# A change to a kernel

A Trainium2 kernel in raw Bass. Each change is traced through the code before it is run; then its result is given, and at the end why.

## The inputs

From the reference program:

~~~python
D_MODEL = 2048
BATCH = 1
SEQ = 256
DEPTH = 2
N_MIXERS = 2
N_RET_LAYERS = (DEPTH + 1) // 2
N_POOL_LAYERS = DEPTH // 2
EPS = 1e-6
N_RET_HEADS = 8
RET_QK_DIM = D_MODEL
RET_V_DIM = 2 * D_MODEL
RET_HEAD_QK = RET_QK_DIM // N_RET_HEADS
RET_HEAD_V = RET_V_DIM // N_RET_HEADS
RET_GATE_DIM = RET_V_DIM
RET_IN_COLS = 2 * RET_QK_DIM + RET_V_DIM + RET_GATE_DIM
RET_CHUNK = 128
ROPE_BASE = 10000.0
POOL_WIDTH = 2 * D_MODEL
POOL_WINDOWS = (2, 4, 8, 16)
POOL_GROUPS = len(POOL_WINDOWS)
POOL_GROUP_DIM = POOL_WIDTH // POOL_GROUPS
DEPTH_2 = 1
CHUNK = 64
PLE_DIM = 256
DN_HEADS = 16
DN_HEAD_DIM = 128
DN_WIDTH = DN_HEADS * DN_HEAD_DIM
SHORT_CONV = 4
CONV_CH = D_MODEL
CONV_KERNEL = 31
N_BRANCHES = 2
IN_SIZES = (3 * DN_WIDTH,
            DN_WIDTH,
            DN_HEADS,
            DN_HEADS,
            2 * CONV_CH,
            CONV_CH,
            N_BRANCHES * D_MODEL)
IN_COLS = sum(IN_SIZES)
_drawn_inputs = setup_inputs
def setup_inputs(seed=0):
    out = dict(first_inputs(seed))
    for name, value in second_inputs(seed + 1).items():
        if name != "x":
            out[name + "_2"] = value
    return out
def setup_inputs(seed=0):
    import zlib
    import numpy as np
    out = dict(_drawn_inputs(seed))
    spreads = {}
    factors = {'pool_b_grp': 8.0, 'b_gate_2': 8.0, 'b_dw_2': 3.751, 'ln_g_2': 2.978, 'ln_b_2': 8.0}
    for name, (base, spread) in spreads.items():
        noise = np.random.default_rng([zlib.crc32(name.encode()), seed]).standard_normal(out[name].shape)
        drawn = base * np.exp(spread * noise) if base else spread * noise
        out[name] = __import__('jax').numpy.asarray(drawn.astype(out[name].dtype))
    for name, factor in factors.items():
        out[name] = (out[name] * factor).astype(out[name].dtype)
    return out
~~~

## The kernel

This version passes the check below. Parts that the changes do not touch are left out, as marked.

~~~python
from contextlib import ExitStack
import concourse.bass as bass
import numpy as np
from concourse import mybir
F32 = mybir.dt.float32
F32R = mybir.dt.float32r
ALU = mybir.AluOpType
ACT = mybir.ActivationFunctionType
AX = mybir.AxisListType
P = 128
SEQ = 256
NT = SEQ // P
# ... lines 13 to 15 left out
QT = NB // P
# ... lines 17 to 33 left out
LV = 33
# ... lines 35 to 40 left out
D_PER, D_N = 4 * K16, 4
# ... lines 42 to 50 left out
G_AT = D_AT + D_PER * D_N
# ... lines 52 to 68 left out
T_N1, T_R, T_N2, T_P, T_N3, T_D, T_Y, T_X3 = 0, 4, 12, 16, 24, 28, 32, 36
M_N1, M_N2, M_FN, M_N3, M_POST, M_PLE = range(6)
def build(nc, dram):
    with ExitStack() as outer:
        sem_of = {}
        def sem(name):
            if name not in sem_of:
                sem_of[name] = outer.enter_context(nc.semaphore(name))
            return sem_of[name]
        def sb(stack, name, shape, dt=F32):
            return stack.enter_context(nc.sbuf_tensor(name, shape, dt))
        raw = sb(outer, "raw", [P, RING, KPC, NB])
        whi = sb(outer, "whi", [P, RING, KPC, NB], F32R)
        wlo = sb(outer, "wlo", [P, RING, KPC, NB], F32R)
        H = sb(outer, "H", [P, NT, DM])
        aH = sb(outer, "aH", [P, 16, SEQ], F32R)
        aL = sb(outer, "aL", [P, 16, SEQ], F32R)
        cols = sb(outer, "cols", [P, C_END])
        con = sb(outer, "con", [P, 4, P])
        ident, ones, upper, maskneg = (con[:, n, :] for n in range(4))
        part = sb(outer, "part", [P, 6, NT, 4])
        ssq = sb(outer, "ssq", [P, 6, NT])
        ms = sb(outer, "ms", [P, 6, NT])
# ... lines 92 to 98 stand in the diff
        with ExitStack() as s:
            XS = sb(s, "XS", [P, NT, DM])
        with ExitStack() as s:
            oH = sb(s, "oH", [P, 32, SEQ], F32R)
            oL = sb(s, "oL", [P, 32, SEQ], F32R)
            with ExitStack() as r:
                dmask = sb(r, "dmask", [P, RET_HEADS, 3 * P])
                rot = sb(r, "rot", [P, 2, NT, HALF])
                with ExitStack() as b:
                    sTL = sb(b, "sTL", [P, 3 * P], F32R)
                roped = sb(r, "roped", [P, NT, 2, 2, HALF])
                rt = sb(r, "rt", [P, 2, NT, 2, HALF])
                sT = rt[:].rearrange("p a t h n -> p (a t h n)")[:, 0:3 * P]
                qkT = sb(r, "qkT", [P, 2, 2, SEQ])
                vH = sb(r, "vH", [P, NT, NB], F32R)
                vL = sb(r, "vL", [P, NT, NB], F32R)
                zR = sb(r, "zR", [P, NT, NB])
                sTH = sb(r, "sTH", [P, 3 * P], F32R)
                oR = sb(r, "oR", [P, NT, NB])
                bst = sb(r, "bst", [P, NT, 6])
                mv = sb(r, "mv", [P, NT, 2])
                rvar = sb(r, "rvar", [P, NT])
                rrs = sb(r, "rrs", [P, NT])
# ... lines 122 to 135 left out
        with ExitStack() as s:
            oaH = sb(s, "oaH", [P, 16, SEQ], F32R)
            oaL = sb(s, "oaL", [P, 16, SEQ], F32R)
            with ExitStack() as r:
# ... lines 140 to 154 left out
                fold = sb(r, "fold", [P, 2 * DN_HEADS])
                cumT = sb(r, "cumT", [2 * DN_HEADS, P])
                xi = sb(r, "xi", [P, ROWS, BLK])
                xt = sb(r, "xt", [P, ROWS * BLK])
                with ExitStack() as b:
                    wbr = sb(b, "wbr", [P, 16, 32])
                    wbp = sb(b, "wbp", [P, 16, P], F32R)
                    bT = sb(b, "bT", [P, SEQ])
                    dtb = sb(b, "dtb", [P, DN_HEADS])
                    alog = sb(b, "alog", [P, DN_HEADS])
                    ea = sb(b, "ea", [P, DN_HEADS])
                    ad = sb(b, "ad", [P, NT, DN_HEADS])
                    sp1 = sb(b, "sp1", [P, NT, DN_HEADS])
                    sp2 = sb(b, "sp2", [P, NT, DN_HEADS])
                iU = sb(r, "iU", [P, NT, HG, P])
                vn = sb(r, "vn", [P, NT, HG, P])
                st = sb(r, "st", [P, HG, P])
                iT = sb(r, "iT", [P, NT, HG, P])
                ke = sb(r, "ke", [P, HG, P])
                sqn = sb(r, "sqn", [P, 2, NT, HG])
                se = sb(r, "se", [P, NT, HG])
                rse = sb(r, "rse", [P, NT, HG])
# ... lines 177 to 182 stand in the diff
            with ExitStack() as r:
                uT = sb(r, "uT", [P, 16, SEQ])
                zbT = sb(r, "zbT", [P, 16, SEQ])
                up = sb(r, "up", [P, QT, LONG - 1 + SEQ])
                wdw = sb(r, "wdw", [P, 16 * LONG])
                bg = sb(r, "bg", [P, NB])
                mx = sb(r, "mx", [P, NT, DM])
                sg = sb(r, "sg", [P, NT, NB])
                sg1 = sb(r, "sg1", [P, NT, NB])
                yl = sb(r, "yl", [P, QT, SEQ])
                yl2 = yl[:].rearrange("p (t x) n -> p t (x n)", t=NT)
                wl = sb(r, "wl", [P, QT * LONG])
                mean = sb(r, "mean", [P, SEQ])
                rln = sb(r, "rln", [P, SEQ])
                ln_tmp = (up[:].rearrange("p c n -> p (c n)")[:, 0:QT * SEQ], yl[:].rearrange("p c n -> p (c n)"))
            with ExitStack() as r:
                ubH = sb(r, "ubH", [P, 16, SEQ], F32R)
                ubL = sb(r, "ubL", [P, 16, SEQ], F32R)
            with ExitStack() as r:
                mo = sb(r, "mo", [P, NT, DM])
                eb = sb(r, "eb", [P, NT, DM])
                rpost = sb(r, "rpost", [P, DM])
# ... lines 205 to 213 left out
        block = outer.enter_context(nc.Block())
# ... lines 215 to 220 left out
        t_ps, t_hi, t_lo = sem("t_ps"), sem("t_hi"), sem("t_lo")
# ... lines 222 to 224 left out
        const_set = sem("const_set")
# ... lines 226 to 270 left out
        def _(sp):
# ... lines 272 to 289 left out
            def delta_dma(i, first):
                q = i * (D_PER // RING) + (D_AT // RING + 2)
                for j in range(D_PER):
# ... lines 293 to 312 left out
                            sp.dma_start(xn[r * BLK:(r + 1) * BLK],
                                         diag_in.rearrange("b m r c -> (b m) (r c)")).then_inc(xn_in, 16)
                    if j == LV - 4:
                        sp.wait_ge(inv_done, i + 1)
                        for r in range(P // BLK):
                            rows = diag_out.rearrange("b m (o r) c -> r (b m) o c", r=P // BLK)[r]
                            sp.dma_start(rows, xi[r * BLK:(r + 1) * BLK]).then_inc(scratch_out, 16)
                    if j == LV - 3:
                        sp.wait_ge(scratch_out, i * 128 + 144)
                        for b in range(P // BLK):
                            cut = slice(b * BLK, (b + 1) * BLK)
                            sp.dma_start(iU[cut].rearrange("p t h n -> p (t h) n")[:, :, cut],
                                         diag_out[b].rearrange("m r c -> r m c")).then_inc(u_in, 16)
            delta_dma(0, True)
            with sp.Fori(1, D_N) as i:
                delta_dma(i, False)
            with sp.Fori(G_AT // RING + 2, CHUNKS // RING) as i:
                for s in range(RING):
                    chunk(i, s)
            out = dram["out"].rearrange("(t p) n -> p t n", p=P)
            for u in range(4):
                sp.wait_ge(out_sb, NT * (u + 1))
                sp.dma_start(out[:, :, u * NB:(u + 1) * NB], eb[:, :, u * NB:(u + 1) * NB]).then_inc(stored, 16)
# ... lines 336 to 342 stand in the diff
            pool.wait_ge(hi_done, RING)
            pool.dma_start(rot[:], dram["rot"]).then_inc(rot_in, 16)
            pool.dma_start(dmask[:], dram["dmask"]).then_inc(rot_in, 16)
            def row_scale(use):
                pool.wait_ge(row_sum, use + 1)
                nc.gpsimd.tensor_scalar(ms[:, use], ssq[:, use], 1.0 / DM, EPS, ALU.mult, ALU.add).then_inc(row_ms, 1)
                pool.wait_ge(row_ms, use + 1)
                nc.gpsimd.tensor_tensor(rstd[:, use], ms[:, use], mhalf[:, 0:NT], ALU.pow).then_inc(row_rstd, 1)
            row_scale(M_N1)
            with pool.Fori(0, R_N) as i:
                pool.wait_ge(bst_done, i * (2 * NT) + 2 * NT)
                nc.gpsimd.tensor_tensor(rvar[:], mv[:, :, 1], epsilon[:, 0:NT], ALU.add).then_inc(rrs_done, 1)
                pool.wait_ge(rrs_done, i * 2 + 1)
                nc.gpsimd.tensor_tensor(rrs[:], rvar[:], mhalf[:, 0:NT], ALU.pow).then_inc(rrs_done, 1)
            pool.wait_ge(row_sq[M_N2], 8)
            pool.dma_start(pM[:], dram["pm"][0]).then_inc(pm_in, 16)
            row_scale(M_N2)
            def bias(i):
                pool.wait_ge(mix_hi, i * 4 + 4)
                pool.dma_start(pB[:], dram["pool_b"][i].to_broadcast([P, GDIM])).then_inc(pb_in, 16)
            bias(0)
            with pool.Fori(1, P_N) as i:
                pool.wait_ge(pb_used, i)
                pool.dma_start(pM[:], dram["pm"][i]).then_inc(pm_in, 16)
                bias(i)
            pool.wait_ge(t_ps, (T_P + 8) * 2)
# ... lines 369 to 383 left out
            pool.dma_start(alog[:], dram["a_log"].to_broadcast([P, DN_HEADS])).then_inc(ba_in, 16)
            pool.dma_start(wcv[:], dram["w_conv"]).then_inc(dn_in, 16)
            pool.dma_start(fold[:], dram["fold"]).then_inc(ba_in, 16)
            def eight(v):
                return v.rearrange("p t h -> p (t h)")
            def inverse(i):
                x = xn.rearrange("p (r c) -> p r c", c=BLK)
                pool.wait_ge(xn_in, i * 80 + 80)
                for n in range(BLK - 1):
                    rows, width = n // 4 + 1, BLK - 1 - n
                    at = i * (2 * BLK - 2) + 2 * n
                    if n:
                        pool.wait_ge(inv_t, at)
                    term = xt[:, 0:rows * width].rearrange("p (r c) -> p r c", c=width)
                    nc.gpsimd.tensor_tensor(term, xi[:, 0:rows, n:n + 1].to_broadcast([P, rows, width]),
                                            x[:, n:n + 1, n + 1:].to_broadcast([P, rows, width]),
                                            ALU.mult).then_inc(inv_t, 1)
                    pool.wait_ge(inv_t, at + 1)
                    ins = nc.gpsimd.tensor_tensor(xi[:, 0:rows, n + 1:], xi[:, 0:rows, n + 1:], term, ALU.add)
                    ins.then_inc(inv_t, 1)
                pool.wait_ge(inv_t, (i + 1) * (2 * BLK - 2))
                pool.sem_inc(inv_done, 1)
# ... lines 406 to 411 stand in the diff
                pool.wait_ge(en_sb, i * 4 + 1)
                nc.gpsimd.tensor_tensor(eight(gk[:]), eight(se[:]), half_up[:], ALU.pow).then_inc(gk_sb, 1)
                if i:
                    pool.wait_ge(rec_ps, (i - 1) * REC + VN1)
                nc.gpsimd.memset(iU[:], 0.0)
                inverse(i)
                pool.wait_ge(sqn_sb, i * 2 + 2)
                nc.gpsimd.tensor_scalar(eight(esq[:]), eight(sqn[:, 1]), EPS, P * EPS, ALU.add,
                                        ALU.mult).then_inc(esq_sb, 1)
            pool.wait_ge(tri_ps, D_N * TRI)
            pool.dma_start(wdw[:], dram["w_long"]).then_inc(g_in, 16)
            nc.gpsimd.memset(up[:, :, 0:LONG - 1], 0.0).then_inc(const_set, 1)
            pool.dma_start(bg[:], dram["b_gate"][0].to_broadcast([P, NB])).then_inc(bg_in, 16)
            out_scale(D_N - 1)
            with pool.Fori(1, 2 * G_N) as i:
                pool.wait_ge(gate_add, i)
                pool.dma_start(bg[:], dram["b_gate"][i].to_broadcast([P, NB])).then_inc(bg_in, 16)
            pool.wait_ge(t_ps, (T_Y + Y_N) * 2)
            pool.dma_start(pT[:], dram["pT"]).then_inc(tail_in, 16)
            pool.dma_start(rpost[:], dram["g_post"].to_broadcast([P, DM])).then_inc(tail_in, 16)
            pool.dma_start(rple[:], dram["g_ple"].to_broadcast([P, DM])).then_inc(tail_in, 16)
            row_scale(M_POST)
            row_scale(M_PLE)
        @block.scalar
        def _(act):
# ... lines 437 to 538 left out
            def group_tail(i, w):
                t_split_hi(i * 2 + (T_P + w), oH, i * 8 + 4 * w, lambda c: i * 8 + (C_PS + 4 * w + c))
# ... lines 541 to 573 left out
            def delta_late(i, n):
                if n == LV:
                    act.wait_ge(tri_ps, i * TRI + M1)
                    act.wait_ge(sqn_sb, i * 2 + 2)
                    nc.scalar.copy(even_blocks(flat(gm)), even_blocks(PS[:, 4:6])).then_inc(m1_sb, 1)
                if n == LV + 2:
                    act.wait_ge(tri_ps, i * TRI + M2)
                    nc.scalar.copy(low(gm), PS[:, 4:6].rearrange("p t (h n) -> p (t h) n", n=P)[:, :, 0:P // 2]
                                   ).then_inc(m1_sb, 1)
                    act.wait_ge(tri_ps, i * TRI + UP)
                    nc.scalar.copy(iU[:].rearrange("p t h n -> p (t h n)"), PS[:, 6:8].rearrange("p b n -> p (b n)")).then_inc(iu_sb, 1)
                if n == LV + 4:
                    act.wait_ge(rec_ps, i * REC + VN0)
                    nc.scalar.copy(vn[:, 0].rearrange("p h n -> p (h n)"), PS[:, 7]).then_inc(rec_sb, 1)
                if n == LV + 5:
                    act.wait_ge(rec_ps, i * REC + ST)
                    nc.scalar.copy(st.rearrange("p h n -> p (h n)"), PS[:, 4]).then_inc(rec_sb, 1)
                if n == LV + 6:
                    act.wait_ge(rec_ps, i * REC + R1)
                    for h in range(HG):
                        nc.scalar.activation(o[:, 1, h], heads(6)[:, 0, h], ACT.Copy,
                                             scale=scalar_of(ecum, i, 1, h)).then_inc(o1_sb, 1)
                    nc.scalar.copy(oD[:, 0], PS[:, 7]).then_inc(o1_sb, 1)
                if n == LV + 7:
                    act.wait_ge(rec_ps, i * REC + VN1)
                    nc.scalar.copy(vn[:, 1].rearrange("p h n -> p (h n)"), PS[:, 4]).then_inc(rec_sb, 1)
# ... lines 600 to 606 stand in the diff
                    w = wcv[:, bass.ds(i * (HG * TAPS) + ((1, 0, 2)[y] * 16 * TAPS + c * TAPS + TAPS - 1), 1)]
                    nc.scalar.activation(yD[:, c], half(2 * (y % 2), c), ACT.Copy, scale=w).then_inc(conv0_sb, 1)
            def delta(i, first):
                q = i * (D_PER // RING) + D_AT // RING
                for j in range(D_PER):
                    split_hi(q, j + RING)
                    if first and j in (1, 3):
                        norm3((j + 3) // 2)
                    if first and j == 4:
                        act.wait_ge(ba_in, 64)
                        for n in (0, 2, 3):
                            ins = nc.scalar.copy(wbp[:, :, n * 32:(n + 1) * 32], wbr[:])
                        ins.then_inc(small_hi, 1)
                        nc.scalar.activation(ea[:], alog[:], ACT.Exp).then_inc(ea_sb, 1)
                    if first and j == 6:
                        act.wait_ge(ba_ps, 1)
                        nc.scalar.copy(bT[:], PS[:, 4, 0:SEQ]).then_inc(cum_sb, 1)
                    delta_late(i, j)
                    if not first:
                        delta_late(i - 1, j + D_PER)
                    if j == 7:
                        if first:
                            act.wait_ge(dn_in, 16)
                        done(act, q, j)
                        conv_first(i, 0)
                        if first:
                            decays()
                    if first and j == 10:
                        act.wait_ge(ba_ps, 3)
                        nc.scalar.copy(cum[:].rearrange("p t h -> p (t h)"), PS[:, 4, 0:NT * DN_HEADS]).then_inc(cum_sb, 1)
                        nc.scalar.copy(cumT[:], PS[0:2 * DN_HEADS, 4, P:2 * P]).then_inc(cum_sb, 1)
                        act.wait_ge(cum_sb, 3)
                        nc.scalar.activation(ecum[:], cum[:], ACT.Exp).then_inc(cum_sb, 1)
                    if j == (11 if first else 8):
                        act.wait_ge(dt_sub, i + 1)
                        nc.scalar.activation(dT[:], dT[:], ACT.Exp).then_inc(dt_sb, 1)
                    if j in (10, 20, 27):
                        y = (j - 9) // 9
                        act.wait_ge(conv_tap, i * 36 + 12 * (y + 1))
                        nc.scalar.activation(kqv[:, y], yD[:], ACT.Silu).then_inc(kqv_sb, 1)
# ... lines 647 to 653 stand in the diff
                        act.wait_ge(q_ps, i + 1)
                        nc.scalar.activation(gm[:].rearrange("p t h n -> p t (h n)"), PS[:, 4:6], ACT.Square).then_inc(sq_sb, 1)
                done(act, q, D_PER - 1)
                nc.scalar.activation(zD[:], PS[:, 2:4], ACT.Silu).then_inc(zd_sb, 1)
            delta(0, True)
            with act.Fori(1, D_N) as i:
                delta(i, False)
            def gated(i, first):
                q = i * (G_PER // RING) + G_AT // RING
                for j in range(G_PER):
                    split_hi(q, j + RING)
                    if first:
                        delta_late(D_N - 1, j + D_PER)
                    if j == 15:
                        done(act, q, j)
                        nc.scalar.activation(sg[:], PS[:, 2:4], ACT.Sigmoid).then_inc(sgb_sb, 1)
                    if j == 23:
                        done(act, q, j)
                        nc.scalar.activation(zbT[:, bass.ds(i * QT, QT)].rearrange("p c n -> p (c n)"),
                                             PS[:, 4:6].rearrange("p b n -> p (b n)"), ACT.Silu).then_inc(zb_sb, 1)
                    if j == 31:
                        act.wait_ge(gate_add, i + 1)
# ... lines 676 to 748 left out
        def _(dve):
# ... lines 750 to 753 left out
            def t_split_lo(use, hi, lo, kt, scale, bank=6):
                for c in range(QT):
# ... lines 756 to 758 left out
                    if scale is None:
                        nc.vector.tensor_tensor(to, half(bank, c), h, ALU.subtract).then_inc(t_lo, 1)
                    else:
                        nc.vector.scalar_tensor_tensor(out=to, in0=half(bank, c), scalar=cols[:, bass.ds(scale(c), 1)],
                                                       in1=h, op0=ALU.mult, op1=ALU.subtract).then_inc(t_lo, 1)
# ... lines 764 to 858 left out
            def group_tail(i, w):
                t_split_lo(i * 2 + (T_P + w), oH, oL, i * 8 + 4 * w, lambda c: i * 8 + (C_PS + 4 * w + c))
            def group(i, first):
                q = i * (P_PER // RING) + P_AT // RING
                for j in range(P_PER):
# ... lines 864 to 884 left out
                    if j in (35, 39):
# ... lines 886 to 889 left out
                        dve.wait_ge(t_ps, i * 4 + (T_P + w) * 2)
# ... lines 891 to 962 left out
            def delta_late(i, n):
                if n == LV - 1:
# ... lines 965 to 967 left out
                if n == LV + 1:
# ... lines 969 to 973 left out
                    ins.then_inc(tu_sb, 1)
                if n == LV + 3:
                    dve.wait_ge(tri_ps, i * TRI + FIN)
                    up, right = slice(0, P // 2), slice(P // 2, P)
                    nc.vector.tensor_copy(iU[up].rearrange("p t h n -> p (t h) n")[:, :, right],
                                          PS[up, 4:6].rearrange("p t (h n) -> p (t h) n", n=P)[:, :, right]
                                          ).then_inc(fin_sb, 1)
                if n == LV + 6:
                    dve.wait_ge(rec_ps, i * REC + R1)
                    for h in range(HG):
                        ins = nc.vector.scalar_tensor_tensor(out=vb[:, 1, h], in0=heads(4)[:, 1, h],
                                                             scalar=scalar_of(necum, i, 1, h), in1=vb[:, 1, h],
                                                             op0=ALU.mult, op1=ALU.add)
                    ins.then_inc(vb1_sb, 1)
                if n == LV + 8:
                    dve.wait_ge(rec_ps, i * REC + O1)
                    dve.wait_ge(o1_sb, i * (HG + 1) + (HG + 1))
                    nc.vector.tensor_tensor(oD[:, 1], PS[:, 5], oD[:, 1], ALU.add).then_inc(o1s_sb, 1)
                if n == LV + 9:
                    dve.wait_ge(osq_sb, i + 1)
                    nc.vector.tensor_reduce(oms[:, 0], qk[:], AX.X, ALU.add).then_inc(omean_sb, 1)
                    dve.wait_ge(omean_sb, i * 2 + 1)
# ... lines 996 to 1002 stand in the diff
                        for h in range(HG):
# ... lines 1004 to 1010 stand in the diff
                for c in range(HG):
                    src = half(2 * (y % 2), c)
                    w = wcv[:, bass.ds(i * (HG * TAPS) + (at + c * TAPS + TAPS - 1 - k), 1)]
                    if k == 1:
                        dve.wait_ge(conv0_sb, i * 12 + (4 * y + c // 2 * 2 + 2))
                    else:
                        dve.wait_ge(conv_tap, i * 36 + (12 * y + HG * (k - 2) + c + 1))
                    nc.vector.scalar_tensor_tensor(out=yD[:, c, k:], in0=src[:, 0:SEQ - k], scalar=w, in1=yD[:, c, k:],
                                                   op0=ALU.mult, op1=ALU.add).then_inc(conv_tap, 1)
            def norms(i, n):
                dve.wait_ge(sq_sb, i * 2 + (n + 1))
                nc.vector.tensor_reduce(sqn[:, n], gm[:], AX.X, ALU.add).then_inc(sqn_sb, 1)
            def key_scales(i):
                dve.wait_ge(sqn_sb, i * 2 + 1)
                nc.vector.tensor_scalar(se[:], sqn[:, 0], EPS, None, ALU.add).then_inc(en_sb, 1)
                dve.wait_ge(en_sb, i * 4 + 1)
                nc.vector.reciprocal(rse[:], se[:]).then_inc(en_sb, 1)
                dve.wait_ge(en_sb, i * 4 + 2)
                group = beta[:, :, bass.ds(i * HG, HG)]
                nc.vector.tensor_tensor(en[:, 0], rse[:], group, ALU.mult).then_inc(en_sb, 1)
                nc.vector.scalar_tensor_tensor(out=en[:, 1], in0=rse[:], scalar=-1.0, in1=group, op0=ALU.mult,
                                               op1=ALU.mult).then_inc(en_sb, 1)
# ... lines 1033 to 1039 left out
            def delta(i, first):
                q = i * (D_PER // RING) + D_AT // RING
                for j in range(D_PER):
# ... lines 1043 to 1051 left out
                        nc.vector.tensor_tensor(wbp[:, :, 32:64], wbr[:], wbp[:, :, 0:32].bitcast(F32),
                                                ALU.subtract).then_inc(small_lo, 1)
                    delta_late(i, j)
                    if not first:
                        delta_late(i - 1, j + D_PER)
                    if first and j == 11:
                        dve.wait_ge(ba_ps, 4)
                        log_decays(i, heads(6))
                    if not first and j == 6:
                        dve.wait_ge(dt_in, i * (16 * NT))
                        log_decays(i, dT)
                    if j == 7:
                        if first:
                            bias_decays()
                        done(dve, q, j)
                        if first:
                            for k in range(1, TAPS):
                                conv(i, 0, k)
                            decays()
                    if not first and 7 <= j <= 9:
                        conv(i, 0, j - 6)
                    if j in (15, 23):
                        done(dve, q, j)
# ... lines 1075 to 1084 stand in the diff
                        dve.wait_ge(a_ps, i + 1)
                        for t in range(NT):
                            for h in range(HG):
                                ins = nc.vector.scalar_tensor_tensor(out=aT[:, t, h], in0=heads(4)[:, t, h],
# ... lines 1089 to 1095 stand in the diff
                        ins.then_inc(ke_sb, 1)
                    if 15 <= j <= 17:
                        conv(i, 1, j - 14)
                    if j == 21:
                        norms(i, 1)
                        dve.wait_ge(qk_ps, i + 1)
                        for t in range(NT):
                            for h in range(HG):
                                ins = nc.vector.scalar_tensor_tensor(out=qk[:, t, h], in0=heads(6)[:, t, h],
                                                                     scalar=en[:, 0, t, h:h + 1], in1=dT[:, t, h],
                                                                     op0=ALU.mult, op1=ALU.mult)
                        ins.then_inc(qk_sb, 1)
                    if 23 <= j <= 25:
                        conv(i, 2, j - 22)
                    if j == 28:
                        dve.wait_ge(v_ps, i + 1)
                        dve.wait_ge(gk_sb, i + 1)
                        for t in range(NT):
                            for h in range(HG):
                                ins = nc.vector.tensor_scalar(vb[:, t, h], heads(6)[:, t, h], gk[:, t, h:h + 1], None, ALU.mult)
                        ins.then_inc(vb_sb, 1)
            delta(0, True)
            with dve.Fori(1, D_N) as i:
# ... lines 1119 to 1127 left out
                        continue
                    dve.wait_ge(long_tap[c], i * LONG + k)
                    to = yl[:, c] if k < LONG - 1 else uT[:, bass.ds(i * QT + c, 1)].rearrange("p a n -> p (a n)")
                    nc.vector.scalar_tensor_tensor(out=to, in0=up[:, c, k:k + SEQ], scalar=w, in1=yl[:, c],
                                                   op0=ALU.mult, op1=ALU.add).then_inc(long_tap[c], 1)
            OWN = 20
            def gated(i, first):
                q = i * (G_PER // RING) + G_AT // RING
                k = OWN
                for j in range(2 * K16):
                    split_lo(q, j + RING)
                    if first:
                        delta_late(D_N - 1, j + D_PER)
                    while not first and k < LONG and (k - OWN) * 14 < (j + 1) * (LONG - OWN):
                        tap(i - 1, k)
                        k += 1
                done(dve, q, 2 * K16 - 1)
                dve.wait_ge(sgb_sb, i + 1)
                if not first:
                    dve.wait_ge(long_tap[QT - 1], i * LONG)
                nc.vector.tensor_tensor(up[:, :, LONG - 1:], PS[:, 0:2].rearrange("p b (c n) -> p (b c) n", c=2),
                                        sg[:].rearrange("p t (x n) -> p (t x) n", x=2), ALU.mult).then_inc(g_read, 1)
# ... lines 1150 to 1156 stand in the diff
                    split_lo(q, j + RING)
                    if j == 31:
                        done(dve, q, j)
                        add_bias(0, sg, i)
                        dve.sem_inc(g_read, 1)
                    while k < OWN and k * (G_PER - 2 * K16) < (j - 2 * K16 + 1) * OWN:
                        tap(i, k)
                        k += 1
                done(dve, q, G_PER - 1)
                dve.wait_ge(ga_sb, i + 1)
                nc.vector.tensor_tensor(mx[:, :, bass.ds(i * NB, NB)], PS[:, 2:4], sg[:], ALU.mult).then_inc(g_read, 1)
            gated(0, True)
            with dve.Fori(1, G_N) as i:
                gated(i, False)
            def join(b, bank, gate):
                dve.wait_ge(gb_sb, b + 1)
                dve.wait_ge(t_ps, b * 2 + T_Y * 2)
                nc.vector.tensor_tensor(yl2, PS[:, bank:bank + 2], gate[:], ALU.mult).then_inc(yt_sb, 1)
                dve.wait_ge(yt_sb, b + 1)
                nc.vector.tensor_tensor(yl2, yl2, mx[:, :, bass.ds(b * NB, NB)], ALU.add).then_inc(ym_sb, 1)
            def branch_tail(b):
                t_split_lo(b + T_Y, oaH, oaL, b * QT, None, 2 * b)
# ... lines 1179 to 1288 left out
        def _(pe):
# ... lines 1290 to 1321 left out
            def spread(use, u, src, ready, value):
                pe.wait_ge(ready, value)
                if use + u > 1:
                    pe.wait_ge(t_lo, (use + u - (1 if u else 0)) * QT)
# ... lines 1326 to 1333 left out
            def head(i, first):
                q = i * (R_PER // RING) + R_AT // RING
                for j in range(R_PER):
                    if first and j in (0, 2, 4, 6):
                        if j in (2, 4):
                            spread(T_N1, j // 2 + 1, H, x_in[j // 2 + 1], 16)
                        pe.wait_ge(t_lo, (T_N1 + j // 2 + 1) * QT)
# ... lines 1341 to 1343 left out
                    if j == 11:
                        pe.wait_ge(rope_done, i * 2 + 2)
                        if first:
                            pe.wait_ge(t_lo, T_R * QT)
                        else:
                            pe.wait_ge(t_lo, i * QT + T_R * QT)
# ... lines 1350 to 1373 left out
            for b in range(4):
                q = (RO_AT + b * K32) // RING
                pe.wait_ge(h_out, b + 1)
                for j in range(K32):
                    if b == 0 and j == K32 - 2:
                        pe.wait_ge(t_lo, (T_R + R_N) * QT)
# ... lines 1380 to 1382 left out
                    if b and j == 2:
                        pe.wait_ge(h_out, 2 + b)
                        pe.wait_ge(t_lo, (T_N2 + b - 1) * QT)
                        transpose_tiles(quarter(H, b - 1))
            def group(i, first):
                q = i * (P_PER // RING) + P_AT // RING
                for j in range(4 * K16):
# ... lines 1390 to 1392 left out
                    if first and j == 6:
                        pe.wait_ge(t_lo, (T_N2 + 4) * QT)
                    chunk_a(q, j, (j % K16) * KPC, aH, aL, 2 * (b % 2), j % K16 == K16 - 1)
                    if j == 1:
                        if first:
                            pe.wait_ge(h_out, 2 + 4)
                            pe.wait_ge(t_lo, (T_N2 + 3) * QT)
# ... lines 1400 to 1421 left out
            def group_tail(i, w):
                pe.wait_ge(mz_sb, i * 2 + (w + 1))
                pe.wait_ge(t_lo, i * (2 * QT) + (T_P + w) * QT)
# ... lines 1425 to 1428 left out
            for b in range(4):
                q = (PO_AT + b * K32) // RING
                pe.wait_ge(h_out, 4 + b + 1)
                for j in range(K32):
                    if b == 0 and j == K32 - 2:
                        pe.wait_ge(t_lo, (T_P + 8) * QT)
# ... lines 1435 to 1452 left out
            def delta_late(i, n):
                low, right = slice(0, P // 2), slice(P // 2, P)
                if n == LV:
# ... lines 1456 to 1463 left out
                if n == LV + 1:
# ... lines 1465 to 1471 left out
                if n == LV + 2:
                    pe.wait_ge(tu_sb, i + 1)
                    by_head(4, lambda t, h: aT[:, t, h], lambda t, h: iT[:, t, h, low], width=P // 2).then_inc(tri_ps, 1)
                    pe.wait_ge(vb_sb, i + 1)
                    turn(6, lambda t, h: iT[:, t, h]).then_inc(tri_ps, 1)
                if n == LV + 3:
                    pe.wait_ge(m1_sb, i * 2 + 2)
                    pe.wait_ge(iu_sb, i + 1)
                    by_head(4, lambda t, h: gm[:, t, h, low], lambda t, h: iU[:, t, h, right], rows=low, at=P // 2,
                            width=P // 2).then_inc(tri_ps, 1)
                if n == LV + 4:
                    pe.wait_ge(fin_sb, i + 1)
                    by_head(7, lambda t, h: iU[:, t, h], lambda t, h: vb[:, t, h], [0]).then_inc(rec_ps, 1)
                if n == LV + 5:
                    pe.wait_ge(rec_sb, i * 3 + 1)
                    by_head(4, lambda t, h: ke[:, h], lambda t, h: vn[:, t, h], [0]).then_inc(rec_ps, 1)
                if n == LV + 6:
                    pe.wait_ge(rec_sb, i * 3 + 2)
                    by_head(5, lambda t, h: kqv[:, 0, h, t * P:(t + 1) * P], lambda t, h: st[:, h], [1])
                    by_head(6, lambda t, h: kqv[:, 1, h, t * P:(t + 1) * P], lambda t, h: st[:, h], [1])
                    by_head(7, lambda t, h: qk[:, t, h], lambda t, h: vn[:, t, h], [0]).then_inc(rec_ps, 1)
                if n == LV + 7:
                    pe.wait_ge(vb1_sb, i + 1)
                    by_head(4, lambda t, h: iU[:, t, h], lambda t, h: vb[:, t, h], [1]).then_inc(rec_ps, 1)
# ... lines 1496 to 1502 stand in the diff
                q = i * (D_PER // RING) + D_AT // RING
                for j in range(D_PER):
                    b = j // K16
                    if j == 0 and not first:
                        pe.wait_ge(conv_tap, i * 36)
                    if j == K16 and not first:
                        pe.wait_ge(zd_sb, i)
                    if j == 2 * K16 or j == 3 * K16:
                        pe.wait_ge(conv_tap, i * 36 + 12 * (b - 1))
                    if first and j in (0, 2, 4, 6):
                        if j in (2, 4):
                            norm3(j // 2 + 1)
                        pe.wait_ge(t_lo, (T_N3 + j // 2 + 1) * QT)
                    if b < 3:
                        chunk_b(q, j, (j % K16) * KPC, 2 * (b % 2), j % K16 == K16 - 1)
# ... lines 1518 to 1524 stand in the diff
                        for k in range(16):
                            mm(PS[:, 4, 0:SEQ], wbp[:, k], aH[:, k], start=k == 0, stop=False)
                            ins = mm(PS[:, 4, 0:SEQ], wbp[:, k], aL[:, k], start=False, stop=k == 15)
                        ins.then_inc(ba_ps, 1)
                    if first and j == 7:
                        pe.wait_ge(cum_sb, 1)
                        for t in range(NT):
                            ins = mm(PS[:, 5, t * 32:(t + 1) * 32], bT[:, t * P:(t + 1) * P], fold[:], start=t == 0, stop=True,
                                     skip_group_check=True)
                        ins.then_inc(ba_ps, 1)
                    if first and j == 10:
                        pe.wait_ge(gl_sb, 1)
                        for t in range(NT):
                            mm(PS[:, 4, t * DN_HEADS:(t + 1) * DN_HEADS], upper, gl[:, t], start=t == 0, stop=True,
                               skip_group_check=True)
                        mm(PS[0:2 * DN_HEADS, 4, P:2 * P], gl[:].rearrange("p t h -> p (t h)"), upper, start=False, stop=True,
                           skip_group_check=True).then_inc(ba_ps, 1)
                    if first and j == 11:
                        pe.wait_ge(cum_sb, 3)
                        for t in range(NT):
                            for h in range(HG):
                                n = t * DN_HEADS + h
                                pick = con[0:2 * DN_HEADS, 0, n:n + 1].to_broadcast([2 * DN_HEADS, P])
# ... lines 1548 to 1554 stand in the diff
                        else:
                            pe.wait_ge(o1_sb, i * (HG + 1))
                            pe.wait_ge(o1s_sb, i)
# ... lines 1558 to 1564 stand in the diff
                        pe.wait_ge(kqv_sb, i * 3 + 2)
                        pe.wait_ge(a_sb, i + 1)
                        if first:
                            pe.wait_ge(ke_sb, 2)
                        else:
                            pe.wait_ge(t_lo, i * QT + T_D * QT)
                        turn(4, lambda t, h: kqv[:, 1, h, t * P:(t + 1) * P]).then_inc(q_ps, 1)
                        by_head(6, lambda t, h: kqv[:, 0, h, t * P:(t + 1) * P],
                                lambda t, h: kqv[:, 1, h, t * P:(t + 1) * P]).then_inc(qk_ps, 1)
                    if j == 28:
                        pe.wait_ge(kqv_sb, i * 3 + 3)
                        pe.wait_ge(qk_sb, i + 1)
                        turn(6, lambda t, h: kqv[:, 2, h, t * P:(t + 1) * P]).then_inc(v_ps, 1)
            delta(0, True)
            with pe.Fori(1, D_N) as i:
                delta(i, False)
            def gated(i, first):
                q = i * (G_PER // RING) + G_AT // RING
                for j in range(G_PER):
                    b, k, last = j // K16, (j % K16) * KPC, j % K16 == K16 - 1
                    if k == 0:
                        if b < 2:
                            pe.wait_ge(g_read, i * 3 + (2 + b))
# ... lines 1588 to 1593 left out
                        if b == 3:
                            pe.wait_ge(g_read, i * 3 + 4)
                            if first:
                                pe.wait_ge(t_lo, (T_D + D_N) * QT)
# ... lines 1598 to 1603 left out
                    if first:
                        delta_late(D_N - 1, j + D_PER)
# ... lines 1606 to 1644 left out
            for b in range(4):
                q = (O_AT + b * K16) // RING
                if b < 2:
                    pe.wait_ge(t_lo, (T_Y + b + 1) * QT)
                else:
                    pe.wait_ge(row_sq[M_POST], NT * (b - 1))
                for j in range(K16):
                    if b == 0 and j == K16 - 2:
                        pe.wait_ge(t_lo, (T_Y + Y_N) * QT)
# ... lines 1654 to 1667 left out
            for b in range(4):
# ... lines 1669 to 1673 left out
                for j in range(K16):
                    if b == 0 and j in (0, 2, 4, 6):
                        if j in (2, 4):
                            norm_x3(j // 2 + 1)
                        pe.wait_ge(t_lo, (T_X3 + j // 2 + 1) * QT)
# ... lines 1679 to 1773 left out
~~~

## The check

Each version is built for the chip and then run in the instruction-level simulator with its race detector on. The run must end, and the outputs must be finite and agree with the reference within bounds. A version can fail by a data race, a semaphore race, a deadlock, NaN or inf, wrong values, a read of memory that it has not written, or a refusal by the build. The simulator fills memory that was never written with NaN and refuses most reads of bytes that still belong to an earlier tile.

## Change 1, to the kernel above

~~~diff
--- before.py
+++ after.py
@@ -92,7 +92,6 @@
         rstd = sb(outer, "rstd", [P, 6, NT])
         both = sb(outer, "both", [P, NT])
         mhalf = sb(outer, "mhalf", [P, 16])
-        half_up = sb(outer, "half_up", [P, 8])
         epsilon = sb(outer, "epsilon", [P, 16])
         carrier = sb(outer, "carrier", [P, 1])
         PS = outer.enter_context(nc.psum_tensor("PS", [P, 8, NB], F32))
@@ -177,6 +176,7 @@
                 en = sb(r, "en", [P, 2, NT, HG])
                 ed = sb(r, "ed", [P, HG])
                 gk = sb(r, "gk", [P, NT, HG])
+                half_up = sb(r, "half_up", [P, 8])
                 esq = sb(r, "esq", [P, NT, HG])
                 oms = sb(r, "oms", [P, 3, NT, HG])
             xn = iT[:].rearrange("p t h n -> p (t h n)")
@@ -336,7 +336,6 @@
             sp.wait_ge(stored, 4 * 16)
         @block.gpsimd
         def _(pool):
-            nc.gpsimd.memset(half_up[:], 0.5)
             nc.gpsimd.memset(mhalf[:], -0.5).then_inc(const_set, 1)
             nc.gpsimd.memset(epsilon[:], EPS).then_inc(const_set, 1)
             pool.wait_ge(const_set, 2)
@@ -406,6 +405,9 @@
             def out_scale(i):
                 pool.wait_ge(omean_sb, i * 2 + 2)
                 nc.gpsimd.tensor_tensor(eight(oms[:, 2]), eight(oms[:, 1]), mhalf[:, 0:8], ALU.pow).then_inc(ors_sb, 1)
+            pool.wait_ge(t_lo, (T_P + 8) * QT)
+            nc.gpsimd.memset(half_up[:], 0.5).then_inc(const_set, 1)
+            pool.wait_ge(const_set, 3)
             for i in range(D_N):
                 if i:
                     out_scale(i - 1)
@@ -600,7 +602,7 @@
                 if n == LV + 9:
                     act.wait_ge(o1s_sb, i + 1)
                     nc.scalar.activation(qk[:].rearrange("p t h n -> p t (h n)"), oD[:], ACT.Square).then_inc(osq_sb, 1)
-                if n == LV + 13:
+                if n == LV + 15:
                     t_split_hi(i + T_D, oaH, i * QT, lambda c: C_DN)
             def conv_first(i, y):
                 for c in range(HG):
@@ -647,7 +649,7 @@
                     if j in (15, 23):
                         done(act, q, j)
                         conv_first(i, j // 8)
-                    if j == (12 if first else 11):
+                    if j == 12:
                         act.wait_ge(k_ps, i + 1)
                         nc.scalar.activation(gm[:].rearrange("p t h n -> p t (h n)"), PS[:, 6:8], ACT.Square).then_inc(sq_sb, 1)
                     if j == 21:
@@ -996,7 +998,7 @@
                     dve.wait_ge(esq_sb, i + 1)
                     nc.vector.scalar_tensor_tensor(out=oms[:, 1], in0=oms[:, 0], scalar=1.0 / P, in1=esq[:], op0=ALU.mult,
                                                    op1=ALU.add).then_inc(omean_sb, 1)
-                if n == LV + 11:
+                if n == LV + 12:
                     dve.wait_ge(ors_sb, i + 1)
                     dve.wait_ge(zd_sb, i + 1)
                     for t in range(NT):
@@ -1004,7 +1006,7 @@
                             ins = nc.vector.scalar_tensor_tensor(out=o[:, t, h], in0=o[:, t, h], scalar=oms[:, 2, t, h:h + 1],
                                                                  in1=zD[:, t, h * P:(h + 1) * P], op0=ALU.mult, op1=ALU.mult)
                     ins.then_inc(od_sb, 1)
-                if n == LV + 13:
+                if n == LV + 15:
                     t_split_lo(i + T_D, oaH, oaL, i * QT, lambda c: C_DN)
             def conv(i, y, k):
                 at = (1, 0, 2)[y] * 16 * TAPS
@@ -1075,10 +1077,10 @@
                     if first and j == 14:
                         dve.wait_ge(cum_sb, 4)
                         nc.vector.tensor_scalar(necum[:], ecum[:], -1.0, None, ALU.mult)
-                    if j == (12 if first else 11):
+                    if j == 12:
                         norms(i, 0)
                         key_scales(i)
-                    if j == (13 if first else 12):
+                    if j == 13:
                         dve.wait_ge(dt_sb, i + 1)
                         dve.wait_ge(en_sb, i * 4 + 4)
                         nc.vector.tensor_tensor(ed[:], en[:, 0, 0], dT[:, 0, :, P - 1], ALU.mult).then_inc(ke_sb, 1)
@@ -1089,7 +1091,7 @@
                                                                      scalar=en[:, 1, t, h:h + 1], in1=dT[:, t, h],
                                                                      op0=ALU.mult, op1=ALU.mult)
                         ins.then_inc(a_sb, 1)
-                    if j == 13:
+                    if j == 14:
                         dve.wait_ge(ke_sb, i * 2 + 1)
                         for h in range(HG):
                             ins = nc.vector.tensor_scalar(ke[:, h], heads(6)[:, 0, h], ed[:, h:h + 1], None, ALU.mult)
@@ -1150,7 +1152,7 @@
                 dve.wait_ge(g_in, 16)
                 nc.vector.tensor_copy(wl[:], wdw[:, bass.ds(i * (QT * LONG), QT * LONG)]).then_inc(wl_set, 1)
                 dve.wait_ge(g_read, i * 3 + 4)
-                dve.wait_ge(const_set, 3)
+                dve.wait_ge(const_set, 4)
                 dve.wait_ge(wl_set, i + 1)
                 k = 0
                 for j in range(2 * K16, G_PER):
@@ -1496,7 +1498,7 @@
                 if n == LV + 8:
                     pe.wait_ge(rec_sb, i * 3 + 3)
                     by_head(5, lambda t, h: qk[:, t, h], lambda t, h: vn[:, t, h], [1]).then_inc(rec_ps, 1)
-                if n == LV + 13:
+                if n == LV + 15:
                     pe.wait_ge(od_sb, i + 1)
                     transpose_tiles(oD)
             def delta(i, first):
@@ -1518,7 +1520,7 @@
                     else:
                         chunk_a(q, j, (j % K16) * KPC, aH, aL, 2 * (b % 2), j % K16 == K16 - 1)
                     delta_late(i, j)
-                    if not first and j + D_PER < LV + 13:
+                    if not first and j + D_PER < LV + 15:
                         delta_late(i - 1, j + D_PER)
                     if first and j == 6:
                         pe.wait_ge(small_lo, 1)
@@ -1548,7 +1550,7 @@
                                 ins = mm(PS[:, 6 + t, h * P:(h + 1) * P], pick, cumT[:], start=h == 0, stop=True,
                                          skip_group_check=True)
                         ins.then_inc(ba_ps, 1)
-                    if j == (12 if first else 11):
+                    if j == 12:
                         pe.wait_ge(kqv_sb, i * 3 + 1)
                         if first:
                             pe.wait_ge(dt_sub, 1)
@@ -1558,7 +1560,7 @@
                         turn(6, lambda t, h: kqv[:, 0, h, t * P:(t + 1) * P]).then_inc(k_ps, 1)
                         by_head(4, lambda t, h: kqv[:, 0, h, t * P:(t + 1) * P],
                                 lambda t, h: kqv[:, 0, h, t * P:(t + 1) * P]).then_inc(a_ps, 1)
-                    if not first and j + D_PER == LV + 13:
+                    if not first and j + D_PER == LV + 15:
                         pe.wait_ge(ke_sb, i * 2 + 2)
                         delta_late(i - 1, j + D_PER)
                     if j == 21:
~~~

### Trace

1. The hunks in diff order.
 - `half_up` leaves the outer stack.
 - `half_up`, [P, 8], enters the delta stack after `gk`.
 - Its memset leaves the head of the Pool queue.
 - The memset returns before the `D_N` loop, behind `t_lo >= (T_P + 8) * QT`, increments `const_set` and waits for 3.
 - ACT: `t_split_hi` into `oaH` moves from n = LV + 13 to LV + 15.
 - ACT: the square of banks 6:8 into `gm` moves to j == 12 on all trips.
 - DVE: the output scaling (`oms`, `zD`, `o`, `od_sb`) moves from LV + 11 to LV + 12.
 - DVE: `t_split_lo` (`oaH`, `oaL`, `t_lo`) moves to LV + 15.
 - DVE: `norms(i, 0)` and `key_scales` go to j == 12, and `ed`/`aT` to 13.
 - DVE: `ke` moves from j 13 to 14.
 - DVE: the `const_set` wait in `gated` becomes 4.
 - PE: `transpose_tiles(oD)` moves to LV + 15, with its two guards in `delta`.
 - PE: the turn into bank 6 and the product into bank 4 go to j == 12.

2. The constants. `for j in range(D_PER)` with `D_PER = 4 * K16` has `done` at j = 7, 15, 23 and `D_PER - 1`. PE ends a group at `j % K16 == K16 - 1`. Hence K16 = 8 and D_PER = 32. In `gated`, DVE calls `done(dve, q, 2 * K16 - 1)` and then waits on `sgb_sb`, which ACT increments after `done(act, q, j)` at `j == 15`. This agrees: 2 * K16 = 16. G_PER is 32, since `j == 31` is its last trip. LV + 12 = 45, LV + 15 = 48. QT = 4, because t_lo counts four per use and NB = 512.

3. `half_up` bytes. `T_P + 8` is 24, so the wait is t_lo >= 96, after the last pooled transpose has been split. Could the new place still lie in `oL`, which PE reads during the pooled output product? `oH` and `oL` occupy 64 KiB. In the delta stack, `oaH`/`oaL` take 32 KiB; `iU`, `vn`, `st`, `iT`, `ke` take 16 KiB just before `half_up`. The tensors of lines 140 to 154 come before those. `kqv` at 12 KiB and `yD`, `zD`, `dT`, `aT`, `gm`, `qk`, `vb`, `o` at 4 KiB each would put `half_up` near 97 KiB, above `oL`. Their declarations are left out, so this is an estimate. The stack `b` takes 11,840 bytes from where `iU` starts, and `iU` through `iT` cover 14,336, so its tensors end below `half_up`.

4. First reader: the Pool instruction for `gk`, after `pool.wait_ge(const_set, 3)` on the same queue. The Trainium skill's page on GPSIMD says consecutive Pool instructions are no barrier between cores; this wait is on the memset's own semaphore. The type and the [P, 8] shape are as before.

5. `const_set`: `mhalf` and `epsilon` give 2, `half_up` gives 3, the halo memset of `up` gives 4. The Pool waits for 3 before the fourth increment is issued. DVE's `dve.wait_ge(const_set, 4)` now stands for the halo. The count is right.

6. A middle trip of `delta`, i = 1, previous head group 0. n = 45 falls at j = 13: DVE waits `ors_sb >= 1`, `zd_sb >= 1`, scales `o`, increments `od_sb`. n = 48 falls at j = 16. PE skips the early call because 48 < 48 is false, and takes the later one: `if not first and j + D_PER == LV + 15`, after `ke_sb >= 4`. Does the transpose hit bank 6 while `gm` or `ke` is still read? `ke_sb` value 4 comes after `ke` at j = 14, and before that `key_scales` waits for `sqn_sb`, which follows ACT's square. The bank is free.

7. DVE at j = 16 of the same trip calls `delta_late(0, 48)` and does `t_split_lo`; ACT does `t_split_hi`. PE at j = 21 waits `t_lo >= i * QT + T_D * QT` = 4 + 112 = 116, which is T_D's 112 plus the split of group 0. Trips 2 and 3 give 120 and 124 likewise. All three loops run j to 31, so n = 48 is reached inside `delta`.

8. j = 12 ordering. DVE does `norms(i, 0)` at 12, `ed` and `aT` at 13, `ke` at 14; PE issues its turn and product at 12. ACT's square at 12 waits `k_ps`, and `dT`'s exponential is at j 8 or 11. No wait points forward.

9. The last group, i = D_N - 1 = 3, is finished in `gated(0, True)`. PE calls `delta_late(D_N - 1, j + D_PER)` in `for j in range(G_PER)`, so n = 48 occurs at j = 16. ACT's `gated` also runs `range(G_PER)` and reaches it. Does DVE? Its call stands in `for j in range(2 * K16):`, so j runs 0 to 15 and n runs 32 to 47. n = 48 is not in that range. Before the change the last event was n = 46, at j = 14, inside it.

10. Could the second DVE loop supply it? `for j in range(2 * K16, G_PER):` is followed by `split_lo(q, j + RING)`, the `j == 31` branch with `add_bias`, and `tap`. It has no `delta_late`. So `t_split_lo(3 + T_D, oaH, oaL, ...)` is never issued on the DVE queue; its four increments are missing and group 3 of `oaL` is never written.

11. The consequence. After `delta`, t_lo holds (T_D + 3) * QT = 31 * 4 = 124. PE in `gated` at b == 3, k == 0 (j = 24), `first`, runs `pe.wait_ge(t_lo, (T_D + D_N) * QT)` = 128. The next DVE instructions that increment t_lo are in `branch_tail`, behind all of `gated`. DVE meets `done(dve, q, j)` at j = 31 first, which needs PE's block b = 3 finished. PE waits on DVE and DVE on PE: a closed cycle on every schedule.

12. Could another place fail sooner? In `gated(0)` ACT writes `sg` at j = 15, before PE's late transpose of `oD` at 16. `sg` starts 57,760 bytes into its stack, beyond the estimated place of the 4 KiB tensors before `iU`; the declarations of `o` and `oD` are left out. Nothing printed makes that overlap certain.

13. Weighing. The Pool move closes on its waits, and the one-trip shift inside `delta` is consistent across the engines. The shift to LV + 15 runs off DVE's 16-trip loop. PE should stop at t_lo = 124 of 128, and the forecast is a deadlock.

Verdict before the run: it deadlocks (chance of passing: 3 in 100).

### Result

The version deadlocked.

~~~text
DeadlockException: Deadlock detected!
simulate(): machine quiescent with 18 timeline(s) still parked — deadlock:
  core 0 I-14183: parked on SemWait { wait: SyncWait { sync_type: semaphore, id: 115, ant_name: Some("t_lo"), wait_mode: sem_ge_imm, wait_value: Some(128), wait_reg: None }, receive_overhead_ns: 12 }
  core 0 I-17231: parked on SemWait { wait: SyncWait { sync_type: semaphore, id: 111, ant_name: Some("lo_done"), wait_mode: sem_ge_reg, wait_value: None, wait_reg: Some("SP_tmp_547") }, receive_overhead_ns: 0 }
  core 0 I-17240: parked on SemWait { wait: SyncWait { sync_type: semaphore, id: 215, ant_name: Some("gate_add"), wait_mode: sem_ge_reg, wait_value: None, wait_reg: Some("Pool_Pool___fori_1216_i_snap_1219") }, receive_overhead_ns: 8 }
  core 0 I-3383: parked on SemWait { wait: SyncWait { sync_type: semaphore, id: 112, ant_name: Some("multiplied"), wait_mode: sem_ge_imm, wait_value: Some(637), wait_reg: None }, receive_overhead_ns: 8 }
  core 0 I-6613: parked on SemWait { wait: SyncWait { sync_type: semaphore, id: 110, ant_name: Some("hi_done"), wait_mode: sem_ge_imm, wait_value: Some(637), wait_reg: None }, receive_overhead_ns: 7 }
[cut]
~~~

## Trying a fix

Steps 9 to 11 found it: `t_lo` parked at 128 is PE's `(T_D + D_N) * QT`, and the message is cut. The repair needs DVE's last split within n = 47; `LV + 14` on all three engines keeps it before DVE writes `up` and ACT writes `sg`.

~~~diff
--- before.py
+++ after.py
@@ -603,5 +603,5 @@
                     act.wait_ge(o1s_sb, i + 1)
                     nc.scalar.activation(qk[:].rearrange("p t h n -> p t (h n)"), oD[:], ACT.Square).then_inc(osq_sb, 1)
-                if n == LV + 15:
+                if n == LV + 14:
                     t_split_hi(i + T_D, oaH, i * QT, lambda c: C_DN)
             def conv_first(i, y):
@@ -1007,5 +1007,5 @@
                                                                  in1=zD[:, t, h * P:(h + 1) * P], op0=ALU.mult, op1=ALU.mult)
                     ins.then_inc(od_sb, 1)
-                if n == LV + 15:
+                if n == LV + 14:
                     t_split_lo(i + T_D, oaH, oaL, i * QT, lambda c: C_DN)
             def conv(i, y, k):
@@ -1499,5 +1499,5 @@
                     pe.wait_ge(rec_sb, i * 3 + 3)
                     by_head(5, lambda t, h: qk[:, t, h], lambda t, h: vn[:, t, h], [1]).then_inc(rec_ps, 1)
-                if n == LV + 15:
+                if n == LV + 14:
                     pe.wait_ge(od_sb, i + 1)
                     transpose_tiles(oD)
@@ -1521,5 +1521,5 @@
                         chunk_a(q, j, (j % K16) * KPC, aH, aL, 2 * (b % 2), j % K16 == K16 - 1)
                     delta_late(i, j)
-                    if not first and j + D_PER < LV + 15:
+                    if not first and j + D_PER < LV + 14:
                         delta_late(i - 1, j + D_PER)
                     if first and j == 6:
@@ -1561,5 +1561,5 @@
                         by_head(4, lambda t, h: kqv[:, 0, h, t * P:(t + 1) * P],
                                 lambda t, h: kqv[:, 0, h, t * P:(t + 1) * P]).then_inc(a_ps, 1)
-                    if not first and j + D_PER == LV + 15:
+                    if not first and j + D_PER == LV + 14:
                         pe.wait_ge(ke_sb, i * 2 + 2)
                         delta_late(i - 1, j + D_PER)
~~~

At n = 47, j = 15, DVE's first `gated` loop reaches the split, so `t_lo` gets to 128. In `delta`, `ke` at j = 14 still precedes the transpose into bank 6, and j = 21 still waits for the split. ACT splits before its `sg` write in the same trip. The remaining risk is the new place of `half_up`, which rests on left-out declarations; it likely lies clear, so a pass is expected. Chance of passing: 88 in 100.

The patched version passed the check.

The run confirms that `t_lo` reaches 128 and that no second fault shows in the simulator; the patched version was not run on a chip. The patch cures the fault and gives up one trip of the shift, leaving the rest of the change. "The repair needs DVE's last split within n = 47" is too strong: a `delta_late` call in DVE's second `gated` loop could also issue it, but after the `up` write, and whether that write would meet `oD` while PE still reads it rests on left-out lines. `half_up`'s place was a guess at left-out declarations.

## Why change 1 failed

The deciding rule comes from the code: a wait passes only if enough increments are issued by instructions that do not themselves need that wait to pass first. Before the change the split's n = 46 lay inside DVE's shorter loop, so the difference between the engines' ranges did no harm. A chip would hang too, since group 3's four increments are absent from the program and the next ones stand behind PE's wait; the Trainium skill's page on debugging hangs lists an unsatisfiable set of semaphore waits as a cause.

The trace in hindsight. The forecast of a deadlock was right. Step 9 decided it by comparing DVE's `range(2 * K16)` with `range(G_PER)` on ACT and PE, and the counts and the cycle of step 11 held. DVE does not get as far as the `done` at j = 31 that step 11 names: `split_lo(q, j + RING)` stands before it and needs ring slots that PE, stopped at j = 24, has not freed. The parked waits on `multiplied` and `hi_done` at 637 fit this, though the lines of the splits are left out.

Step 2's value of 32 for G_PER does not follow. Nothing printed makes j == 31 the last trip, and DVE's separate `done(dve, q, G_PER - 1)` after the loop, before it reads `PS[:, 2:4]`, points to a longer loop. The forecast needs only that `range(G_PER)` reaches j = 24.

The place of `half_up` in step 3 and the overlap of `sg` in step 12 rested on left-out declarations. The patched version keeps the change's `half_up` move and its memset, which brings `const_set` to 3, so the simulator's pass settles the first doubt for the simulator only. The second was not tested by the patched version: there PE's last transpose comes at j = 15 instead of 16, and ACT's split, which follows it, stands before the `sg` write.

To carry over. When an event keyed to a trip index is moved, check for each engine that takes part that some loop still calls it at that index for every group, the last above all, where the caller may be a shorter loop.
